# Transformer block: sparse attention, gated recurrence and squared-ReLU MLP

A Trainium2 kernel in raw Bass, and a series of changes to it. Each change is traced through the code, then its result is given.

The kernel runs one transformer block over 1024 tokens in eight chunks of 128: norm, input projection, sparse attention, a gated recurrence with per-chunk decay sums, output projection and a squared-ReLU MLP. PE does transposes and matmuls, with the fp32 operands of the large projections split into high and low parts and multiplied in three passes. ACT does exponentials, logarithms, squares and PSUM copies, DVE does reductions, scans and elementwise work, Pool prepares buffers, and SP carries loads and the final stores. Many buffers are placed at explicit SBUF offsets, and later phases overlay the bytes of earlier ones. Engines are ordered by counting semaphores, such as `o_free`, `bc_done`, `rows_low` and `res_out`, whose counts run on across loops and phases.

## The inputs

The reference program's inputs, by name, type and shape:

~~~text
x: float32 [1, 1024, 1024]
attn_norm: float32 [1, 1024]
w_in: float32 [1, 1024, 3352]
q_norm: float32 [1, 64]
k_norm: float32 [1, 64]
cmp_pe_k: float32 [1, 32, 64]
cmp_w1_k: float32 [1, 2048, 128]
cmp_w2_k: float32 [1, 128, 64]
cmp_pe_v: float32 [1, 32, 64]
cmp_w1_v: float32 [1, 2048, 128]
cmp_w2_v: float32 [1, 128, 64]
nsa_out_norm: float32 [1, 512]
hgrn_lb: float32 [2, 512]
hgrn_out_norm: float32 [1, 128]
w_out: float32 [1, 1024, 1024]
mlp_norm: float32 [1, 1024]
w_mlp_in: float32 [1, 1024, 4096]
w_mlp_out: float32 [1, 4096, 1024]
~~~

## The kernel

This version passes the check below. Parts that the changes do not touch are left out, as marked.

~~~python
import numpy as np
import concourse.bass as bass
from concourse import mybir
F32 = mybir.dt.float32
F32R = mybir.dt.float32r
BF16 = mybir.dt.bfloat16
I32 = mybir.dt.int32
ALU = mybir.AluOpType
ACT = mybir.ActivationFunctionType
AX = mybir.AxisListType.X
P = 128
S = 1024
D = 1024
NT = S // P
KC = D // P
NH, NG, DK = 8, 2, 64
HPG = NH // NG
CMP_LEN, CMP_STRIDE = 32, 16
NCMP = (S - CMP_LEN) // CMP_STRIDE + 1
NCP = NCMP + 1
CMP_STEPS = CMP_LEN // 2
WIN_T = 512 // P
HH = 4
FF = 4096
BW = 512
EPS = 1e-6
NEG = -1e30
Q0, KC0, VC0, KS0, VS0, KW0, VW0, GT0 = 0, 512, 640, 768, 896, 1024, 1152, 1280
NSAW = 1304
HQ0, HI0 = NSAW, NSAW + 1024
NHEADCOL = KW0 // DK + NG
TAIL = NSAW - 2 * BW
LEVELS = [64, 32, 16, 8, 4, 2, 1]
NF = FF // BW
def as_bf16(a):
    return np.ascontiguousarray((a.view(np.uint32) >> 16).astype(np.uint16))
# ... lines 37 to 60 left out
    def __init__(self, sem):
        self.sem, self.base, self.n = sem, 0, 0
    def mark(self, ins):
        self.n += 1
        return ins.then_inc(self.sem, 1)
    def now(self):
        return self.base + self.n
    def wait(self, eng):
        eng.wait_ge(self.sem, self.now())
    def enter(self, trip, per):
        self.start, self.per = self.base + self.n, per
        self.base, self.n = trip * per + self.start, 0
    def leave(self, trips):
        assert self.n == self.per, (self.n, self.per)
        self.base, self.n = self.start + trips * self.per, 0
class Items:
# ... lines 77 to 116 left out
    def place(self):
        last = [-1] * S_BANKS
        self.banks, self.before = [], []
        for j, (kind, _, _, tiles) in enumerate(self.items):
            choices = [[b] for b in range(S_BANKS)] if len(tiles) <= 4 else [[b, b + 1] for b in range(S_BANKS - 1)]
            mine = min(choices, key=lambda c: (any(self.output_near(last[b], j) for b in c), max(last[b] for b in c)))
            self.banks.append(mine)
            self.before.append([last[b] for b in mine if last[b] >= 0])
            for b in mine:
                last[b] = j
    def output_near(self, u, j):
        near = u >= 0 and self.items[u][0] == "cmp" and j < u + AHEAD + 3
        return near
    def pair(self, j):
        hh, k = divmod(j, self.per_head)
        return NT * hh + (k - 1) // 2
    def pair_end(self, n):
        return (NT + 1) * (n // NT) + 2 + n % NT
    def _prep(self, hh):
        self.prep[hh] = [len(self.groups), len(self.groups) + 1]
        for half in range(2):
            self.groups.append(dict(item=None, hh=hh, half=half, n=4))
PREP_AT = 9
PT_SLOTS = 10
P_SLOTS = 4
AHEAD = 3
S_BANKS = 4
T_BANK = 4
O_BANK = 6
D_SLOTS, E_SLOTS, X_SLOTS = 4, 3, 4
A_BANKS = (0, 1, 5, 6)
def program(nc, x, attn_norm, w_in, q_norm, k_norm, cmp_pe_k, cmp_w1_k, cmp_w2_k, cmp_pe_v, cmp_w1_v,
# ... lines 149 to 152 left out
    def sb(name, shape, dt, offset=None):
        if offset is None:
            n = 2 if dt == BF16 else 4
            for k in shape[1:]:
                n *= k
            n = (n + 31) // 32 * 32
            offset = at["small"]
            at["small"] += n
        return nc.alloc_sbuf_tensor_at(name, list(shape), dt, offset=base + offset)
    HT_H = sb("hT_high", [P, KC, S], F32R, 0)
    HT_L = sb("hT_low", [P, KC, S], F32R, 32768)
    RING = 4
# ... lines 165 to 167 left out
    NSA_AT, FM_AT, HV_AT = 90112, 131840, 164608
# ... lines 169 to 179 left out
    w1 = sb("cmp_w1", [P, 2, CMP_STEPS, P], F32, HV_AT)
    pairs = sb("cmp_tokens", [P, 2, NG, S // 2 + CMP_STEPS], F32, HV_AT + 16384)
    KS_H = sb("k_high", [P, 2, NG, S], F32R, 0)
    KS_L = sb("k_low", [P, 2, NG, S], F32R, 16384)
    QT = sb("q_stack", [P, 2, S], F32R, 32768)
    probs = sb("probs", [P, P_SLOTS, S], F32, 65536)
    pT = sb("probs_T", [P, PT_SLOTS, BW], F32, 40960)
    masks = sb("masks", [P, 3 * P], BF16, 61440)
    cmask = sb("cmask", [P, NT * NCP], BF16, 62464)
    cdiff = sb("cmp_diff", [P, BW], F32, 81920)
    stage = sb("stage", [P, 2, NT, 2, DK], F32)
    hk = sb("hgrn_k", [P, NT, BW], F32, 0)
    hlf = sb("hgrn_logf", [P, 4, 2 * BW], F32, 16384)
    hE = sb("hgrn_exp", [P, E_SLOTS, BW], F32, 16384)
    hK0 = sb("hgrn_k0", [P, BW], F32, 22528)
    hX = sb("hgrn_kq", [P, X_SLOTS, BW], F32, 24576)
    hD = sb("hgrn_diff", [P, D_SLOTS, BW], F32, 32768)
    tree = sb("tree_masks", [P, len(LEVELS) + 1, P], I32, 40960)
    hA = sb("hgrn_A", [P, BW], F32, 45056)
    hQe = sb("hgrn_qe", [P, BW], F32, 47104)
    hKd = sb("hgrn_kend", [P, BW], F32, 49152)
    hKT = sb("hgrn_kendT", [P, BW], F32, 51200)
    hst = sb("hgrn_state", [P, BW], F32, 53248)
    hDe = sb("hgrn_dend", [P, BW], F32, 55296)
    hEe = sb("hgrn_eend", [P, 2, BW], F32, 57344)
    hone = sb("hgrn_reset", [P, 2 * BW], F32, 61440)
    x1 = sb("x1", [P, NT, D], F32, FM_AT)
    row2 = sb("mixed_rows", [P, 2, D], F32, 197376)
    h1_H = sb("hidden_high", [P, 4, S], F32R, NSA_AT)
    h1_L = sb("hidden_low", [P, 4, S], F32R, NSA_AT + 16384)
    relu = sb("relu", [P, 4, BW], F32, HV_AT)
    relu2 = sb("relu_squared", [P, 4, BW], F32, HV_AT + 8192)
    junk2 = sb("squares2", [P, 2, D], F32, HV_AT + 16384)
    gain2 = sb("mlp_gain", [P, D], F32, HV_AT + 24576)
    rope = sb("rope", [P, NT, 16], F32)
    eye = sb("eye", [P, P], F32)
    qg = sb("q_gain", [P, DK], F32)
    kg = sb("k_gain", [P, DK], F32)
    gates = sb("gates", [P, NT, 24], F32)
    valid = sb("valid", [P, NT], F32)
    ssq, rs_a, rs_t, rstd = (sb(n, [P, 64], F32) for n in ("sums_of_squares", "rsqrt_a", "rsqrt_t", "rstd"))
    eps = sb("eps", [P, 1], F32)
    pe_sb = sb("pe_rows", [CMP_STEPS, 2, P], F32, 197376)
    lb_rows = sb("lb_rows", [2 * HH, P], F32, 197376 + 1024)
    negmax = sb("negmax", [P, 34], F32, 63488)
    rsums = sb("row_sums", [P, 2, NT, 2], F32, 63648)
    coef = sb("coef", [P, 2, NT, 2], F32, 63776)
    cmx = sb("cmp_max", [P, 3, NT], F32, 63904)
    cbias = sb("cmp_bias", [P, 2], F32)
    lb = sb("lb", [P, 6, HH], F32)
    w2 = sb("cmp_w2", [P, 2, 2, DK], F32)
    kc_H = sb("cmp_k_high", [P, NG, NCP], F32R)
    kc_L = sb("cmp_k_low", [P, NG, NCP], F32R)
    vc = sb("cmp_v", [P, 2, NG, DK], F32)
    assert base + at["small"] <= nc.sbuf_usable_end, (base, at["small"], nc.sbuf_usable_end)
    ps = nc.alloc_psum_tensor("ps", [P, 8, BW], F32)
    ps_bf = None
    def sem(name):
        return nc.alloc_semaphore(name)
# ... lines 239 to 244 left out
    w_used = sem("w_used")
    sums_ready = sem("sums_ready")
    logs_ready = sem("logs_ready")
    root_ready = sem("root_ready")
    norm_step = sem("norm_step")
    rows_ready = sem("rows_ready")
    rowsT_done = sem("rowsT_done")
    rows_high = sem("rows_high")
    rows_low = sem("rows_low")
# ... lines 254 to 286 left out
    t_loaded = sem("tree_masks_loaded")
    fill_set = sem("hgrn_fill")
    ln_done = sem("hgrn_ln")
    k_done = sem("hgrn_one_minus_f")
    bc_done = sem("hgrn_sums")
# ... lines 292 to 325 left out
    NCONST = 12
    def stand_alone(eng):
        eng.sem_inc(waits_passed[eng is nc.vector])
    chunk_no = {"sp": 0, "pool": 0, "pe": 0}
    def load_chunk(eng, n, j, src, width=BW, first=False):
        if not first:
            eng.wait_ge(w_split, n + j - RING + 1)
        eng.dma_start(w_raw[:, j % RING, 0:width], src).then_inc(w_loaded[j % RING], 16)
    def split_chunk(eng, n, n4, j, width=BW, first=False):
        s = j % RING
        eng.wait_ge(w_loaded[s], (n4 + j // RING + 1) * 16)
        if not first:
            eng.wait_ge(w_used, n + j - RING + 1)
        stand_alone(eng)
        eng.tensor_copy(w_high[:, s, 0:width], w_raw[:, s, 0:width]).then_inc(w_highs, 1)
        eng.wait_ge(w_highs, n + j + 1)
        eng.tensor_tensor(w_low[:, s, 0:width], w_raw[:, s, 0:width],
                          w_high[:, s, 0:width].bitcast(F32), ALU.subtract).then_inc(w_split, 1)
    def three_passes(out_ap, a_hl, b_hl, first, last):
        ins = None
        for n, (i, j) in enumerate(((0, 0), (0, 1), (1, 0))):
            ins = nc.tensor.matmul(out_ap, a_hl[i], b_hl[j], start=first and n == 0, stop=last and n == 2)
        return ins
    def chunk_signals(ins, b, k, full):
        if b == 7:
            ins.then_inc(w_used, 1)
        elif k == KC - 1:
            ins.then_inc(full, 1)
    def rows_chunk(pe, n, j, width, full, bank_free=None):
        s, k = j % RING, j % KC
        pe.wait_ge(w_split, n + j + 1)
        for t in range(NT):
            if k == 0 and bank_free is not None:
                bank_free(t)
            a = [h[:, k, t * P:(t + 1) * P] for h in (HT_H, HT_L)]
            b = [w[:, s, 0:width] for w in (w_high, w_low)]
            chunk_signals(three_passes(ps[:, t, 0:width], a, b, k == 0, k == KC - 1), t, k, full)
    def cols_chunk(pe, n, j, full, bank_free=None):
        s, k = j % RING, j % KC
        pe.wait_ge(w_split, n + j + 1)
        for b in range(8):
            c, half = divmod(b, 2)
            if k == 0 and bank_free is not None:
                bank_free(b)
            a = [w[:, s, c * P:(c + 1) * P] for w in (w_high, w_low)]
            r = [h[:, k, half * BW:(half + 1) * BW] for h in (HT_H, HT_L)]
            chunk_signals(three_passes(ps[:, b, :], a, r, k == 0, k == KC - 1), b, k, full)
    def transpose_rows(pe, r, t, src):
        pe.wait_ge(rows_ready, NT * r + t + 1)
        for j in range(2):
            n = 2 * t + j
            if n >= 4:
                pe.wait_ge(rows_low, 16 * r + n - 3)
            for q in range(4):
                c = 4 * j + q
                ins = nc.tensor.transpose(ps[:, n % 4, q * P:(q + 1) * P], src[:, t % 2, c * P:(c + 1) * P], eye[:])
            ins.then_inc(rowsT_done, 1)
    def hT_slice(h, j, t):
        return h[:, 4 * j:4 * j + 4, t * P:(t + 1) * P]
    def bank4(b):
        return ps[:, b, :].rearrange("p (q c) -> p q c", q=4)
    def high_half(act, r, n, j, t):
        act.wait_ge(rowsT_done, 16 * r + n + 1)
        nc.scalar.activation(hT_slice(HT_H, j, t), bank4(n % 4), ACT.Copy).then_inc(rows_high, 1)
    def low_half(dve, r, n, j, t):
        dve.wait_ge(rows_high, 16 * r + n + 1)
        nc.vector.tensor_tensor(hT_slice(HT_L, j, t), bank4(n % 4), hT_slice(HT_H, j, t).bitcast(F32),
                                ALU.subtract).then_inc(rows_low, 1)
    def high_rows(act, r, t):
        for j in range(2):
            high_half(act, r, 2 * t + j, j, t)
    def low_rows(dve, r, t):
        for j in range(2):
            low_half(dve, r, 2 * t + j, j, t)
# ... lines 400 to 402 left out
    head_bufs = [b[:, :, 0:NHEADCOL] for b in (hsum, hrs_a, hrs_t, hrstd)]
    def cols_of(a, b):
        return [x[:, a:b] for x in norm_bufs]
    def root_act(act, bufs, width):
        sums, _, log, root = bufs
        n = roots["act"] = roots["act"] + 1
        act.activation(log, sums, ACT.Ln, bias=eps[:, 0:1], scale=1.0 / width).then_inc(logs_ready, 1)
        act.wait_ge(logs_ready, n)
        act.activation(root, log, ACT.Exp, scale=-0.5).then_inc(root_ready, 1)
    def root_dve(dve, bufs, width):
        n = roots["dve"] = roots["dve"] + 1
        dve.wait_ge(root_ready, n)
        sums, a, t, r = bufs
        vnorm.mark(dve.tensor_scalar(a, sums, 1.0 / width, EPS, ALU.mult, ALU.add))
        vnorm.mark(dve.tensor_tensor(t, r, r, ALU.mult))
        vnorm.wait(dve)
        vnorm.mark(dve.tensor_tensor(t, t, a, ALU.mult))
        vnorm.wait(dve)
        vnorm.mark(dve.tensor_scalar(t, t, -0.5, 1.5, ALU.mult, ALU.add))
        vnorm.wait(dve)
        vnorm.mark(dve.tensor_tensor(r, r, t, ALU.mult))
        vnorm.wait(dve)
    hid2 = nsa[:, 0, KC0:KC0 + 2 * P]
    hid_e = nsa[:, 1, KC0:KC0 + P].rearrange("p (g n) -> p g n", g=NG)[:, :, 0:NCMP]
    CW = NCMP + 2
    hid_all = [ps[:, 5 + kv, 0:NG * CW].rearrange("p (g n) -> p g n", g=NG) for kv in range(2)]
    hid_ps = [h[:, :, 0:NCMP] for h in hid_all]
    def pair_tokens(eng_copy, kv, b):
        for g in range(NG):
            for a in range(2):
                eng_copy(pairs[a * DK:(a + 1) * DK, kv, g, b * BW // 2:(b + 1) * BW // 2],
                         ps[g * DK:(g + 1) * DK, 1 + 2 * kv + b, a:BW:2]).then_inc(tok_pairs[b], 1)
    it = Items()
    def key_stack(tensor, m):
        return tensor[:, m // 4, (m // 2) % 2, (m % 2) * BW:(m % 2 + 1) * BW]
    def stack_half(pe, m, slot, half):
        for q in range(4):
            ins = nc.tensor.transpose(ps[:, T_BANK + m % 2, q * P:(q + 1) * P],
                                      stage[:, slot, 4 * half + q, :, :].rearrange("p a d -> p (a d)"), eye[:])
        ins.then_inc(t_full, 1)
    def scores_view(j):
        w = len(it.items[j][3]) * P
        b = it.banks[j]
        return ps[:, b[0], 0:w] if w <= BW else ps[:, b[0]:b[0] + 2, 0:w // 2]
    def pt_free(eng, m, ib):
        n = it.groups[m]["ptn"] - PT_SLOTS
        if n >= 0:
            old = [u for u in it.groups if u.get("ptn") == n][0]
            eng.wait_ge(pv_done, ib + (old["item"] + 1))
    def tree_halves(ap, b):
        v = ap.rearrange("p (n c) -> p n c", c=2 * b)
        return v[:, :, 0:b], v[:, :, b:2 * b]
    def per_head(ap):
        return ap.rearrange("p (h t) -> p h t", h=HH)
# ... lines 457 to 461 left out
    W_OUT_AT = 8 * len(blocks)
    MLP_AT = W_OUT_AT + 16
    with nc.Block() as block:
        @block.sync
        def _(sp):
# ... lines 467 to 486 left out
            for blk in range(2):
                for k in range(KC):
                    if blk == 0 and k == RING:
                        sp.wait_ge(st_ready, NT + 1)
                        for t in range(NT):
                            sp.dma_start(x1[:, t, :], x[0, t * P:(t + 1) * P, :]).then_inc(x2_loaded, 16)
                    load_chunk(sp, W_OUT_AT, blk * KC + k, w_out[0, k * P:(k + 1) * P, blk * BW:(blk + 1) * BW])
            sp.wait_ge(rows_ready, 2 * NT)
            sp.dma_start(gain2[:], mlp_norm[0].partition_broadcast(P)).then_inc(g2_loaded, 16)
            with sp.Fori(0, NF) as i:
                for j in range(KC):
                    load_chunk(sp, i * 16 + MLP_AT, j, w_mlp_in[0, j * P:(j + 1) * P, bass.ds(i * BW, BW)])
                for j in range(KC):
                    half, fc = divmod(j, 4)
                    load_chunk(sp, i * 16 + MLP_AT, KC + j,
                               w_mlp_out[0, bass.ds(i * BW + fc * P, P), half * BW:(half + 1) * BW])
            for t in range(NT):
                sp.wait_ge(res_out, 16 * (NF + 1) - NT + t + 1)
                sp.dma_start(out[0, t * P:(t + 1) * P, :], x1[:, t, :]).then_inc(out_sent, 16)
            sp.wait_ge(out_sent, 16 * NT)
        @block.gpsimd
        def _(pool):
# ... lines 509 to 517 left out
            def stage_head(n, slot, src):
                pool.tensor_copy(stage[:, slot, :, :, :], src.unsqueeze(2).to_broadcast([P, NT, 2, DK])).then_inc(stage_ready, 1)
# ... lines 520 to 523 left out
                col = (KS0, KW0)[n // 2] + (n % 2) * DK
                stage_head(n, n % 2, nsa[:, :, col:col + DK])
            with pool.Fori(0, NG) as g:
                with pool.Fori(0, 2) as pr:
                    for hh in range(2):
                        done = it.prep[hh][1] + 1
                        per = -(-(2 * len(it.groups) + done + 2 - 2 * hh) // 3)
                        pool.wait_ge(t_full, (g * 2 + pr) * per + (6 + 2 * hh))
                        stand_alone(pool)
                        stage_head(None, hh, nsa[:, :, bass.ds(g * 256 + pr * 128 + hh * DK, DK)])
            pool.wait_ge(o_free, 72)
            pool.memset(hone[:], 1.0).then_inc(fill_set, 1)
            pool.wait_ge(fill_set, 1)
            pool.memset(hone[:].rearrange("p (n t) -> p n t", t=P)[:, :, 0:1], 0.0).then_inc(fill_set, 1)
            for n in range(4):
                f2 = fm[:, 1, 2 * n:2 * n + 2, :, :].rearrange("p c h t -> p (c h t)")
                pool.tensor_scalar(hk[:, 2 * n:2 * n + 2, :].rearrange("p c x -> p (c x)"), f2, -1.0, 1.0,
                                   ALU.mult, ALU.add).then_inc(k_done, 1)
            pool.wait_ge(bc_done, 4)
            with pool.Fori(0, NT) as c:
                bc = fm[:, 1, bass.ds(c, 1), :, :].rearrange("p a h t -> p (a h t)")
                k_c = hk[:, bass.ds(c, 1), :].rearrange("p a x -> p (a x)")
                for n, b in enumerate(LEVELS):
                    if n >= D_SLOTS:
                        pool.wait_ge(e_ready, c * 7 + (n - D_SLOTS + 1))
# ... lines 549 to 565 left out
        def _(act):
# ... lines 567 to 576 left out
            for g in range(2):
                for t in range(4 * g, 4 * g + 4):
                    act.wait_ge(x_loaded[t], 16)
                    act.activation(junk[:, t % 2, :], x_in[:, t, :], ACT.Square, accum_out=ssq[:, t:t + 1])\
                        .then_inc(sums_ready, 1)
                    act.wait_ge(sums_ready, t + 1)
                root_act(act, cols_of(4 * g, 4 * g + 4), D)
                if g:
                    for t in range(4):
# ... lines 586 to 588 left out
            def evacuate(b, blk, dst, func=ACT.Copy):
                if b < 7:
                    act.wait_ge(proj_full, blk * 7 + b + 1)
                else:
                    act.wait_ge(w_used, (blk + 1) * KC)
                act.activation(dst, ps[:, b, 0:dst.shape[-1]] if len(dst.shape) == 2 else
                               ps[:, b, :].rearrange("p (c t) -> p c t", t=P), func).then_inc(proj_out, 1)
            for t in range(NT):
# ... lines 597 to 600 left out
            for t in range(NT):
                if t >= 2:
                    act.wait_ge(sq_summed, t - 1)
                else:
                    act.wait_ge(proj_out, 24)
                act.activation(sq[:, t % 2, :], nsa[:, t, 0:NHEADCOL * DK], ACT.Square).then_inc(sq_ready, 1)
            act.activation(gates[:, :, :], nsa[:, :, GT0:NSAW], ACT.Sigmoid).then_inc(gates_done, 1)
            act.wait_ge(sq_summed, NT)
# ... lines 609 to 642 left out
            def att_act(g, pr):
                i = g * 2 + pr
                tb, ab, ib = i * len(it.groups) + 8, i * it.n_act + 8, i * len(it.items)
                def prep(hh):
                    for half, m in enumerate(it.prep[hh]):
                        act.wait_ge(t_full, tb + (m + 1))
                        act.activation(QT[:, hh, half * BW:(half + 1) * BW], ps[:, T_BANK + m % 2, :], ACT.Copy).then_inc(t_act, 1)
                def exponentials(j):
                    kind, hh, t, tiles = it.items[j]
                    act.wait_ge(max_done, ib + (j + 1))
                    act.wait_ge(t_full, tb + (it.of[j - P_SLOTS][-1] + 1 if j >= P_SLOTS else 0))
                    if kind == "cmp":
                        act.activation(probs[:, j % P_SLOTS, 0:BW], cdiff[:], ACT.Exp).then_inc(exp_done, 1)
# ... lines 656 to 663 left out
                    act.activation(o, sv, ACT.Exp, bias=negmax[:, j:j + 1],
                                   accum_out=rsums[:, hh, t, int(kind == "win"):int(kind == "win") + 1]).then_inc(exp_done, 1)
                prep(0)
                exponentials(0)
# ... lines 668 to 673 left out
                            act.wait_ge(t_full, tb + (m + 1))
                            pt_free(act, m, ib)
                            n = it.groups[m]["n"] * P
                            act.activation(pT[:, it.groups[m]["pt"], 0:n], ps[:, T_BANK + m % 2, 0:n], ACT.Copy).then_inc(t_act, 1)
                    if j + 2 < len(it.items):
                        exponentials(j + 2)
            with act.Fori(0, NG) as g:
                with act.Fori(0, 2) as pr:
                    att_act(g, pr)
            act.wait_ge(o_free, 72)
            for n in range(4):
                f2 = fm[:, 1, 2 * n:2 * n + 2, :, :].rearrange("p c h t -> p (c h t)")
                act.activation(hlf[:, n, :], f2, ACT.Ln).then_inc(ln_done, 1)
            for t in range(NT):
                if t >= 2:
                    act.wait_ge(ysum_ready, t - 1)
                act.activation(junk_mix[t % 2], nsa[:, t, 0:BW], ACT.Square, accum_out=ssq[:, t:t + 1]).then_inc(ysum_ready, 1)
            act.wait_ge(ysum_ready, NT)
            root_act(act, cols_of(0, NT), BW)
            with act.Fori(0, NT) as c:
                bc = fm[:, 1, bass.ds(c, 1), :, :].rearrange("p a h t -> p (a h t)")
                for n, b in enumerate(LEVELS):
                    act.wait_ge(d_ready, c * 7 + (n + 1))
                    if n >= E_SLOTS:
                        act.wait_ge(x_ready, c * 14 + 2 * (n - E_SLOTS + 1))
# ... lines 699 to 702 left out
                act.activation(hK0[:], hk[:, bass.ds(c, 1), :].rearrange("p a x -> p (a x)"), ACT.Copy).then_inc(k0_ready, 1)
                act.wait_ge(de_ready, c + 1)
                act.activation(hEe[:, 1, :], hDe[:], ACT.Exp).then_inc(ee_ready, 1)
                act.activation(hEe[:, 0, :], bc, ACT.Exp).then_inc(eb_ready, 1)
                act.wait_ge(KT_full, c + 1)
                act.activation(hKT[:], ps[:, 3, :], ACT.Copy).then_inc(KT_ready, 1)
                act.wait_ge(st_full, c + 1)
                act.activation(hv[:, 0, bass.ds(c, 1), :].rearrange("p a x -> p (a x)"), ps[:, 2, :], ACT.Copy)\
                    .then_inc(ho_out, 1)
            act.wait_ge(st_ready, NT + 1)
            act.wait_ge(ho_out, NT)
            for g in range(2):
                for t in range(4 * g, 4 * g + 4):
                    for h in range(HH):
                        n = NT + HH * t + h
                        if n >= NT + 2:
                            act.wait_ge(ysum_ready, n - 1)
                        act.activation(junk_mix[n % 2][:, 0:P], hv[:, 0, t, h * P:(h + 1) * P], ACT.Square,
                                       accum_out=ssq[:, n:n + 1]).then_inc(ysum_ready, 1)
                act.wait_ge(ysum_ready, NT + 4 * HH * (g + 1))
                root_act(act, cols_of(NT + 4 * HH * g, NT + 4 * HH * (g + 1)), P)
                for n in range(4 * g, 4 * g + (4 if g == 0 else 12)):
                    high_half(act, 1, n, *divmod(n, NT))
            for g in range(2):
                for t in range(4 * g, 4 * g + 4):
                    act.wait_ge(res_out, NT + t + 1)
                    if t >= 2:
                        act.wait_ge(sum2_ready, t - 1)
                    act.activation(junk2[:, t % 2, :], x1[:, t, :], ACT.Square, accum_out=ssq[:, 48 + t:49 + t]).then_inc(sum2_ready, 1)
                act.wait_ge(sum2_ready, 4 * (g + 1))
                root_act(act, cols_of(48 + 4 * g, 52 + 4 * g), D)
            for t in range(NT):
                high_rows(act, 2, t)
            with act.Fori(0, NF) as i:
                def high(b):
                    act.wait_ge(sqd, i * 8 + (b + 1))
                    c, half = divmod(b, 2)
                    act.activation(h1_H[:, c, half * BW:(half + 1) * BW], relu2[:, b % 4, :], ACT.Copy).then_inc(h_high, 1)
                for b in range(8):
                    if b < 7:
                        act.wait_ge(m1_full, i * 7 + (b + 1))
                    else:
                        act.wait_ge(w_used, i * 16 + (MLP_AT + KC))
                    act.activation(relu[:, b % 4, :], ps[:, b, :], ACT.Relu).then_inc(m1_out, 1)
# ... lines 747 to 750 left out
        def _(dve):
            dve.wait_ge(c_loaded, 16 * NCONST)
            def rows(t):
                if t >= 2:
                    dve.wait_ge(rowsT_done, 2 * (t - 1))
                dve.scalar_tensor_tensor(row[:, t % 2, :], x_in[:, t, :], rstd[:, t:t + 1], gain_row[:],
                                         ALU.mult, ALU.mult).then_inc(rows_ready, 1)
            for g in range(2):
                root_dve(dve, cols_of(4 * g, 4 * g + 4), D)
                for t in range(4 * g, 4 * g + 4):
                    rows(t)
                    if t:
                        low_rows(dve, 0, t - 1)
            low_rows(dve, 0, NT - 1)
            for t in range(NT):
                dve.wait_ge(sq_ready, t + 1)
                dve.tensor_reduce(hsum[:, t, 0:NHEADCOL],
                                  sq[:, t % 2, :].rearrange("p (h d) -> p h d", d=DK), AX, ALU.add).then_inc(sq_summed, 1)
            st = Steps(prep_step)
            st.mark(dve.tensor_scalar(qg[:], qg[:], DK ** -0.5, None, ALU.mult))
            dve.wait_ge(gates_done, 1)
            g0 = gates[:, :, :].rearrange("p t (h b) -> p t h b", b=3)[:, :, :, 0]
            st.mark(dve.tensor_tensor(g0, g0, valid[:].unsqueeze(2).to_broadcast([P, NT, NH]), ALU.mult))
            root_dve(dve, head_bufs, DK)
            with dve.Fori(0, NT) as t:
                st.enter(t, 16)
# ... lines 777 to 788 left out
                for part in range(2):
                    if part == 0:
                        ra, rb = qv[:, :, 0:8], qv[:, :, 8:16]
                        co, si = (rope[:, bass.ds(t, 1), 8 * i:8 * i + 8].to_broadcast([P, NH, 8]) for i in range(2))
                        tm = [rtmp[:, i, 0:64].rearrange("p (h e) -> p h e", e=8) for i in range(4)]
                    else:
                        ra, rb = kv[:, :, :, 0:8], kv[:, :, :, 8:16]
                        co, si = (rope[:, bass.ds(t, 1), 8 * i:8 * i + 8].unsqueeze(1).to_broadcast([P, 3, NG, 8]) for i in range(2))
# ... lines 797 to 800 left out
                    st.mark(dve.tensor_tensor(ra, tm[0], tm[1], ALU.subtract))
                    st.mark(dve.tensor_tensor(rb, tm[2], tm[3], ALU.add))
                st.wait(dve)
            st.leave(NT)
# ... lines 805 to 823 left out
            for kv in range(2):
# ... lines 825 to 828 left out
                for a in range(2):
                    ins = dve.scalar_tensor_tensor(hid2.rearrange("p (g a n) -> p g a n", g=NG, a=2)[:, :, a, 0:NCMP],
                                                   hid_ps[kv], cbias[:, kv:kv + 1], hid_e, ALU.add, ALU.mult)
                    ins.then_inc(hid_ready, 1) if a else hs.mark(ins)
                if kv == 0:
                    dve.wait_ge(cmp_high, 1)
# ... lines 835 to 844 left out
            def att_dve(g, pr):
                i = g * 2 + pr
                tb, ab, vb, ib = i * len(it.groups) + 8, i * it.n_act + 8, i * it.n_dve + 8, i * len(it.items)
                def prep(hh):
                    for half, m in enumerate(it.prep[hh]):
                        dve.wait_ge(t_act, ab + it.groups[m]["act_after"])
                        q = QT[DK:P, hh, half * BW:(half + 1) * BW]
                        dve.tensor_tensor(q, ps[DK:P, T_BANK + m % 2, :], q.bitcast(F32), ALU.subtract).then_inc(t_dve, 1)
                def maximum(j):
                    kind, hh, t, tiles = it.items[j]
                    dve.wait_ge(qk_done, ib + (j + 1))
                    if kind != "cmp":
                        sv = scores_view(j)
                        dve.tensor_reduce(negmax[:, j:j + 1], sv, AX if len(sv.shape) == 2 else mybir.AxisListType.XY,
                                          ALU.max, negate=True).then_inc(max_done, 1)
                        return
# ... lines 861 to 865 left out
                def finalize(j):
# ... lines 867 to 891 left out
                    o_bank = O_BANK + it.pair(j) % 2
                    at_.mark(dve.scalar_tensor_tensor(y, ps[:, o_bank, 0:DK], coef[:, hh, t, 0:1], y, ALU.mult, ALU.add))
                    at_.wait(dve)
                    dve.scalar_tensor_tensor(y, ps[:, o_bank, DK:2 * DK], coef[:, hh, t, 1:2], y, ALU.mult, ALU.add)\
                        .then_inc(o_free, 1)
                prep(0)
                maximum(0)
                maximum(1)
                for j in range(len(it.items)):
# ... lines 901 to 905 left out
                    if kind == "cmp":
                        dve.wait_ge(exp_done, ib + (j + 1))
                        dve.tensor_reduce(cmx[:, 1, :], probs[:, j % P_SLOTS, 0:BW].rearrange("p (t n) -> p t n", n=NCP),
                                          AX, ALU.add).then_inc(csum_done, 1)
                    for m in it.of[j]:
                        if it.groups[m]["dve"]:
                            dve.wait_ge(t_full, tb + (m + 1))
                            pt_free(dve, m, ib)
                            n = it.groups[m]["n"] * P
                            dve.tensor_copy(pT[:, it.groups[m]["pt"], 0:n], ps[:, T_BANK + m % 2, 0:n]).then_inc(t_dve, 1)
                    if j >= 2:
                        if it.items[j - 2][0] == "cmp":
                            dve.wait_ge(csum_done, i * 2 + (it.items[j - 2][1] + 1))
                        finalize(j - 2)
                finalize(len(it.items) - 1)
            with dve.Fori(0, NG) as g:
                with dve.Fori(0, 2) as pr:
                    at_.enter(g * 2 + pr, 2 * (3 + 3 * NT))
                    att_dve(g, pr)
            at_.leave(4)
            dve.wait_ge(fill_set, 2)
            dve.wait_ge(t_full, 8 + 4 * len(it.groups))
            dve.memset(hA[:], 0.0)
            dve.memset(hst[:], 0.0).then_inc(st_ready, 1)
            for n in range(4):
                f2 = fm[:, 1, 2 * n:2 * n + 2, :, :].rearrange("p c h t -> p (c h t)")
                dve.wait_ge(ln_done, n + 1)
                dve.wait_ge(k_done, n + 1)
                dve.tensor_tensor_scan(f2, hone[:], hlf[:, n, :], 0.0, ALU.mult, ALU.add).then_inc(bc_done, 1)
            dve.wait_ge(bc_done, 4)
            dve.wait_ge(t_loaded, 16)
            root_dve(dve, cols_of(0, NT), BW)
            dve.wait_ge(g_loaded, 32)
            sst, mx = Steps(st_step), Steps(mix_step)
            with dve.Fori(0, NT) as c:
                sst.enter(c, HH - 1)
                mx.enter(c, 2)
                q_c = fm[:, 0, bass.ds(c, 1), :, :].rearrange("p a h t -> p (a h t)")
                k_c = hk[:, bass.ds(c, 1), :].rearrange("p a x -> p (a x)")
                def merge(u):
                    dve.wait_ge(A_full, c * 8 + (u + 1))
                    if u:
                        dve.wait_ge(A_merged, c * 8 + u)
                    stand_alone(dve)
                    dve.copy_predicated(per_head(hA[:]), tree[:, u, :].unsqueeze(1).to_broadcast([P, HH, P]),
                                        per_head(ps[:, A_BANKS[u % len(A_BANKS)], :])).then_inc(A_merged, 1)
                for n, b in enumerate(LEVELS):
                    dve.wait_ge(e_half, c * 7 + (n + 1))
                    if n >= X_SLOTS:
                        dve.wait_ge(A_full, c * 8 + (n - X_SLOTS + 1))
                    x_, e_ = tree_halves(hX[:, n % X_SLOTS, :], b), tree_halves(hE[:, n % E_SLOTS, :], b)
                    dve.tensor_tensor(x_[1], tree_halves(q_c, b)[1], e_[1], ALU.mult).then_inc(x_ready, 1)
                    dve.wait_ge(e_ready, c * 7 + (n + 1))
# ... lines 959 to 967 left out
                y = nsa[:, bass.ds(c, 1), 0:BW].rearrange("p a x -> p (a x)")
                mx.mark(dve.scalar_tensor_tensor(y, y, rstd[:, bass.ds(c, 1)], ngain, ALU.mult, ALU.mult))
                dve.wait_ge(st_full, c + 1)
                for h in range(HH):
                    cols = slice(h * P, (h + 1) * P)
                    ins = dve.scalar_tensor_tensor(hst[:, cols], hst[:, cols], hEe[:, 0, (h + 1) * P - 1:(h + 1) * P],
                                                   ps[:, 4, cols], ALU.mult, ALU.add)
                    ins.then_inc(st_ready, 1) if h == HH - 1 else sst.mark(ins)
            sst.leave(NT)
            mx.leave(NT)
            mx.wait(dve)
            for g in range(2):
                root_dve(dve, cols_of(NT + 4 * HH * g, NT + 4 * HH * (g + 1)), P)
                for t in range(4 * g, 4 * g + 4):
                    o = hv[:, 0, t, :]
                    mx.mark(dve.tensor_tensor(per_head(o), per_head(o), rstd[:, NT + HH * t:NT + HH * (t + 1)].unsqueeze(2)
                                              .to_broadcast([P, HH, P]), ALU.mult))
                    low_half(dve, 1, t, 0, t)
                    mx.wait(dve)
                    dve.tensor_tensor(o, o, hv[:, 1, t, :], ALU.mult).then_inc(rows_ready, 1)
            for t in range(NT):
                low_half(dve, 1, NT + t, 1, t)
            def add_banks(full, count, used, half):
                for t in range(NT):
                    if t < 7:
                        dve.wait_ge(full, count + (t + 1))
                    else:
                        dve.wait_ge(w_used, used)
                    xs = x1[:, t, half * BW:(half + 1) * BW]
                    dve.tensor_tensor(xs, ps[:, t, :], xs, ALU.add).then_inc(res_out, 1)
            dve.wait_ge(x2_loaded, 16 * NT)
            for half in range(2):
                add_banks(wo_full, 7 * half, W_OUT_AT + KC * (half + 1), half)
            dve.wait_ge(g2_loaded, 16)
            for g in range(2):
                root_dve(dve, cols_of(48 + 4 * g, 52 + 4 * g), D)
                for t in range(4 * g, 4 * g + 4):
                    if t < 2:
                        dve.wait_ge(rowsT_done, 32)
                    else:
                        dve.wait_ge(rowsT_done, 32 + 2 * (t - 1))
                    dve.scalar_tensor_tensor(row2[:, t % 2, :], x1[:, t, :], rstd[:, 48 + t:49 + t], gain2[:],
                                             ALU.mult, ALU.mult).then_inc(rows_ready, 1)
                    if t:
                        low_rows(dve, 2, t - 1)
            low_rows(dve, 2, NT - 1)
            with dve.Fori(0, NF) as i:
                def low(b):
                    dve.wait_ge(h_high, i * 8 + (b + 1))
                    c, half = divmod(b, 2)
                    cols = slice(half * BW, (half + 1) * BW)
                    dve.tensor_tensor(h1_L[:, c, cols], relu2[:, b % 4, :], h1_H[:, c, cols].bitcast(F32), ALU.subtract)\
                        .then_inc(h_low, 1)
                for b in range(8):
                    dve.wait_ge(m1_out, i * 8 + (b + 1))
                    dve.tensor_tensor(relu2[:, b % 4, :], relu[:, b % 4, :], relu[:, b % 4, :], ALU.mult).then_inc(sqd, 1)
                    if b:
# ... lines 1025 to 1029 left out
        def _(pe):
# ... lines 1031 to 1033 left out
            def compress_pe(pe):
# ... lines 1035 to 1055 left out
                for kv in range(2):
                    pe.wait_ge(hid_ready, kv + 1)
                    h2 = hid2.rearrange("p (g a n) -> p g a n", g=NG, a=2)
                    if kv == 0:
                        nc.tensor.matmul(ps[:, 0, 0:P].rearrange("p (g n) -> p g n", g=NG), w2[:, 0, :, :].rearrange("p a d -> p (a d)"),
                                         h2[:, :, 0, :], start=True, stop=True).then_inc(cmp_full, 1)
                    else:
                        for g in range(NG):
                            ins = nc.tensor.matmul(ps[:, 7, g * DK:(g + 1) * DK], h2[:, g, :, :].rearrange("p a n -> p (a n)"),
# ... lines 1065 to 1071 left out
            def freed(blk):
                return lambda b: pe.wait_ge(proj_out, (blk - 1) * 8 + (b + 1))
# ... lines 1074 to 1095 left out
                def bank_free(m):
                    if m < 2:
                        pe.wait_ge(t_act, ab)
                        pe.wait_ge(t_dve, vb)
                        return
                    u = it.groups[m - 2]
                    if u["act"]:
                        pe.wait_ge(t_act, ab + u["act_after"])
                    if u["dve"]:
                        pe.wait_ge(t_dve, vb + u["dve_after"])
                def prep(hh):
                    pe.wait_ge(stage_ready, i * 2 + (4 + hh + 1))
                    for half, m in enumerate(it.prep[hh]):
                        bank_free(m)
                        stack_half(pe, m, hh, half)
# ... lines 1111 to 1149 left out
                def transposes(j):
                    pe.wait_ge(exp_done, ib + (j + 1))
                    for m in it.of[j]:
                        bank_free(m)
                        u = it.groups[m]
                        for q in range(u["n"]):
                            ins = nc.tensor.transpose(ps[:, T_BANK + m % 2, q * P:(q + 1) * P],
                                                      probs[:, j % P_SLOTS, (u["first"] + q) * P:(u["first"] + q + 1) * P], eye[:])
                        ins.then_inc(t_full, 1)
# ... lines 1159 to 1194 left out
            with pe.Fori(0, NG) as g:
                with pe.Fori(0, 2) as pr:
                    att_pe(g, pr)
            pe.wait_ge(bc_done, 4)
            with pe.Fori(0, NT) as c:
                def product(u, lhs, rhs):
                    for h in range(HH):
                        ins = nc.tensor.matmul(ps[:, A_BANKS[u % len(A_BANKS)], h * P:(h + 1) * P], lhs(h), rhs(h),
                                               start=True, stop=True)
                    ins.then_inc(A_full, 1)
# ... lines 1205 to 1233 left out
            for n in range(2 * NT):
                j, t = divmod(n, NT)
                if j:
                    pe.wait_ge(rows_ready, NT + t + 1)
                if n >= 4:
                    pe.wait_ge(rows_low, 16 + n - 3)
                for q in range(4):
                    src = hv[:, 0, t, q * P:(q + 1) * P] if j else nsa[:, t, q * P:(q + 1) * P]
                    ins = nc.tensor.transpose(ps[:, n % 4, q * P:(q + 1) * P], src, eye[:])
                ins.then_inc(rowsT_done, 1)
            pe.wait_ge(rows_low, 32)
            for j in range(16):
                rows_chunk(pe, W_OUT_AT, j, BW, wo_full,
                           (lambda b: pe.wait_ge(res_out, b + 1)) if j >= KC else None)
            pe.wait_ge(res_out, 16)
            for t in range(NT):
                transpose_rows(pe, 2, t, row2)
            pe.wait_ge(rows_low, 48)
            with pe.Fori(0, NF) as i:
                n = i * 16 + MLP_AT
                for j in range(KC):
                    cols_chunk(pe, n, j, m1_full, lambda b: pe.wait_ge(res_out, i * 16 + (8 + b + 1)))
                for j in range(KC):
                    half, fc = divmod(j, 4)
# ... lines 1258 to 1261 left out
                    for t in range(NT):
                        if fc == 0:
                            if half == 0:
                                pe.wait_ge(m1_out, i * 8 + (t + 1))
                            else:
                                pe.wait_ge(res_out, i * 16 + (16 + t + 1))
                        a = [h[:, fc, t * P:(t + 1) * P] for h in (h1_H, h1_L)]
                        r = [w[:, s_, :] for w in (w_high, w_low)]
# ... lines 1270 to 1274 left out
_INS = ["x", "attn_norm", "w_in", "q_norm", "k_norm", "cmp_pe_k", "cmp_w1_k", "cmp_w2_k", "cmp_pe_v", "cmp_w1_v",
        "cmp_w2_v", "nsa_out_norm", "hgrn_lb", "hgrn_out_norm", "w_out", "mlp_norm", "w_mlp_in", "w_mlp_out"]
def kernel(**inputs):
# ... lines 1278 to 1285 left out
    for name, a in data.items():
        arrays[f"in_{name}_dram"] = a
        args.append(nc.dram_tensor(f"in_{name}_dram", a.shape, _mybir.dt.from_np(a.dtype), kind="ExternalInput").ap())
    out = nc.dram_tensor("out_0_dram", (1, S, D), _mybir.dt.float32, kind="ExternalOutput").ap()
# ... lines 1290 to 1293 left out
~~~

## The check

Each version is built for the chip and then run in the instruction-level simulator with its race detector on. The run must end, and the outputs must be finite and agree with the reference within bounds. A version can fail by a data race (a PSUM bank conflict among them), a semaphore race, a deadlock, NaN or inf, wrong values, a read of memory that it has not written, or a refusal by the build. The simulator fills memory that was never written with NaN and refuses most reads of bytes that still belong to an earlier tile.

## Change 1, to the kernel above

~~~diff
--- before.py
+++ after.py
@@ -931,7 +931,7 @@
                 f2 = fm[:, 1, 2 * n:2 * n + 2, :, :].rearrange("p c h t -> p (c h t)")
                 dve.wait_ge(ln_done, n + 1)
                 dve.wait_ge(k_done, n + 1)
-                dve.tensor_tensor_scan(f2, hone[:], hlf[:, n, :], 0.0, ALU.mult, ALU.add).then_inc(bc_done, 1)
+                dve.tensor_tensor_scan(f2, hone[:], hlf[:, n % 2, :], 0.0, ALU.mult, ALU.add).then_inc(bc_done, 1)
             dve.wait_ge(bc_done, 4)
             dve.wait_ge(t_loaded, 16)
             root_dve(dve, cols_of(0, NT), BW)
~~~

The four `tensor_tensor_scan` calls now read `hlf` slot `n % 2` instead of slot `n`. Two things are to be checked: whether the slot each scan reads holds the `Ln` of the same `f2` block, and whether the `ln_done` wait at `n + 1` covers the last write to that slot before the scan reads it.

ACT writes `hlf[:, n, :]`, so slot `n` holds the `Ln` of block `n`, and a block is chunks `2 * n` and `2 * n + 1` of `fm[:, 1]`. The scans now read slots 0, 1, 0, 1. Scans 0 and 1 take their own blocks. Scan 2 takes the logarithms of chunks 0 and 1 and writes their running sums into the `f2` of chunks 4 and 5; scan 3 does the same from chunks 2 and 3 into chunks 6 and 7. Slots 2 and 3 are filled and never read.

Each scan waits for `ln_done` at `n + 1`. Slots 0 and 1 are written by the first two `Ln` calls on ACT's strict FIFO queue, and no later call rewrites them. The bytes are therefore written and settled when read: no race, no unwritten memory, and every semaphore count is met.

The chunk loop takes `bc` from `fm[:, 1]`. Tokens 512 to 1023 thus decay by the sums of tokens 0 to 511, while `hk` still comes from their own gates. The run ends with finite, wrong output.

Verdict: it gives wrong values.

Result: the version gave wrong values.

~~~text
output 0 (1, 1024, 1024): relative error 2.846e-02 (under 2e-2 is asked for); farthest at (0, 963, 52): -18.45825958251953 for 20.38196563720703
~~~

## Change 2, to the kernel above

~~~diff
--- before.py
+++ after.py
@@ -189,7 +189,7 @@
     cdiff = sb("cmp_diff", [P, BW], F32, 81920)
     stage = sb("stage", [P, 2, NT, 2, DK], F32)
     hk = sb("hgrn_k", [P, NT, BW], F32, 0)
-    hlf = sb("hgrn_logf", [P, 4, 2 * BW], F32, 16384)
+    hlf = sb("hgrn_logf", [P, 2, 2 * BW], F32, 16384)
     hE = sb("hgrn_exp", [P, E_SLOTS, BW], F32, 16384)
     hK0 = sb("hgrn_k0", [P, BW], F32, 22528)
     hX = sb("hgrn_kq", [P, X_SLOTS, BW], F32, 24576)
@@ -533,6 +533,8 @@
                         stage_head(None, hh, nsa[:, :, bass.ds(g * 256 + pr * 128 + hh * DK, DK)])
             pool.wait_ge(o_free, 72)
             pool.memset(hone[:], 1.0).then_inc(fill_set, 1)
+            pool.memset(hA[:], 0.0).then_inc(fill_set, 1)
+            pool.memset(hX[:, :, :], 0.0).then_inc(fill_set, 1)
             pool.wait_ge(fill_set, 1)
             pool.memset(hone[:].rearrange("p (n t) -> p n t", t=P)[:, :, 0:1], 0.0).then_inc(fill_set, 1)
             for n in range(4):
@@ -683,7 +685,9 @@
             act.wait_ge(o_free, 72)
             for n in range(4):
                 f2 = fm[:, 1, 2 * n:2 * n + 2, :, :].rearrange("p c h t -> p (c h t)")
-                act.activation(hlf[:, n, :], f2, ACT.Ln).then_inc(ln_done, 1)
+                if n >= 2:
+                    act.wait_ge(bc_done, n - 1)
+                act.activation(hlf[:, n % 2, :], f2, ACT.Ln).then_inc(ln_done, 1)
             for t in range(NT):
                 if t >= 2:
                     act.wait_ge(ysum_ready, t - 1)
@@ -923,15 +927,14 @@
                     at_.enter(g * 2 + pr, 2 * (3 + 3 * NT))
                     att_dve(g, pr)
             at_.leave(4)
-            dve.wait_ge(fill_set, 2)
+            dve.wait_ge(fill_set, 4)
             dve.wait_ge(t_full, 8 + 4 * len(it.groups))
-            dve.memset(hA[:], 0.0)
             dve.memset(hst[:], 0.0).then_inc(st_ready, 1)
             for n in range(4):
                 f2 = fm[:, 1, 2 * n:2 * n + 2, :, :].rearrange("p c h t -> p (c h t)")
                 dve.wait_ge(ln_done, n + 1)
                 dve.wait_ge(k_done, n + 1)
-                dve.tensor_tensor_scan(f2, hone[:], hlf[:, n, :], 0.0, ALU.mult, ALU.add).then_inc(bc_done, 1)
+                dve.tensor_tensor_scan(f2, hone[:], hlf[:, n % 2, :], 0.0, ALU.mult, ALU.add).then_inc(bc_done, 1)
             dve.wait_ge(bc_done, 4)
             dve.wait_ge(t_loaded, 16)
             root_dve(dve, cols_of(0, NT), BW)
~~~

`hlf` shrinks to two alternating slots guarded by `bc_done`, and Pool now zeroes `hA`, in place of DVE, and `hX`, with DVE waiting for `fill_set` at 4. Two things are to be checked: whether the bytes under `hA` and `hX` have no remaining reader or writer once `o_free` reaches 72, and whether `bc_done` at `n - 1` orders each `hlf` rewrite after the scan of that slot.

`pair_end(15)` is 18, so four attention trips bring `o_free` to 72 at DVE's last accumulate. `hX` is bytes 24576 to 32768, the upper half of `KS_L`; `hA` is 45056 to 47104, slot 2 of `pT`. Scores from `KS_L` and products from `pT` are what those accumulates consume, and the Trainium skill (PSUM — Partial Sum Buffer) states that matmuls complete in program order, so nothing still reads either. The new `hlf` ends at 24576 and `tree` at 45056, where `hX` and `hA` begin.

Pool adds to `fill_set` four times: `hone`, `hA`, `hX`, reset columns. Its FIFO makes the first increment `hone`'s, so `pool.wait_ge(fill_set, 1)` keeps its meaning, and DVE's wait at 4 covers all four before it uses them.

`Ln` 2 waits for `bc_done` at 1 and `Ln` 3 at 2: scan 0 has left slot 0, scan 1 slot 1. Those scans need `ln_done` and `k_done` of 1 and 2, given without any `bc_done` wait, so no circle forms. Scans 2 and 3 wait for `ln_done` 3 and 4, the rewrites.

Verdict: it passes the check.

Result: the version passed the check.

## Change 3, to the kernel above

~~~diff
--- before.py
+++ after.py
@@ -218,6 +218,7 @@
     gates = sb("gates", [P, NT, 24], F32)
     valid = sb("valid", [P, NT], F32)
     ssq, rs_a, rs_t, rstd = (sb(n, [P, 64], F32) for n in ("sums_of_squares", "rsqrt_a", "rsqrt_t", "rstd"))
+    ssq2 = sb("sums_of_halves", [P, 2, NT], F32)
     eps = sb("eps", [P, 1], F32)
     pe_sb = sb("pe_rows", [CMP_STEPS, 2, P], F32, 197376)
     lb_rows = sb("lb_rows", [2 * HH, P], F32, 197376 + 1024)
@@ -712,6 +713,8 @@
             act.wait_ge(st_ready, NT + 1)
             act.wait_ge(ho_out, NT)
             for g in range(2):
+                for n in range(4 * g, 4 * g + 4):
+                    high_half(act, 1, n, 0, n)
                 for t in range(4 * g, 4 * g + 4):
                     for h in range(HH):
                         n = NT + HH * t + h
@@ -721,16 +724,20 @@
                                        accum_out=ssq[:, n:n + 1]).then_inc(ysum_ready, 1)
                 act.wait_ge(ysum_ready, NT + 4 * HH * (g + 1))
                 root_act(act, cols_of(NT + 4 * HH * g, NT + 4 * HH * (g + 1)), P)
-                for n in range(4 * g, 4 * g + (4 if g == 0 else 12)):
-                    high_half(act, 1, n, *divmod(n, NT))
-            for g in range(2):
-                for t in range(4 * g, 4 * g + 4):
-                    act.wait_ge(res_out, NT + t + 1)
-                    if t >= 2:
-                        act.wait_ge(sum2_ready, t - 1)
-                    act.activation(junk2[:, t % 2, :], x1[:, t, :], ACT.Square, accum_out=ssq[:, 48 + t:49 + t]).then_inc(sum2_ready, 1)
-                act.wait_ge(sum2_ready, 4 * (g + 1))
-                root_act(act, cols_of(48 + 4 * g, 52 + 4 * g), D)
+            for t in range(NT):
+                high_half(act, 1, NT + t, 1, t)
+            for half in range(2):
+                for t in range(NT):
+                    n = NT * half + t
+                    act.wait_ge(res_out, n + 1)
+                    if n >= 2:
+                        act.wait_ge(sum2_ready, n - 1)
+                    act.activation(junk2[:, t % 2, 0:BW], x1[:, t, half * BW:(half + 1) * BW], ACT.Square,
+                                   accum_out=ssq2[:, half, t:t + 1]).then_inc(sum2_ready, 1)
+                    if half and t % 4 == 3:
+                        g = t // 4
+                        act.wait_ge(sums_ready, NT + g + 1)
+                        root_act(act, cols_of(48 + 4 * g, 52 + 4 * g), D)
             for t in range(NT):
                 high_rows(act, 2, t)
             with act.Fori(0, NF) as i:
@@ -977,12 +984,13 @@
             mx.leave(NT)
             mx.wait(dve)
             for g in range(2):
+                for t in range(4 * g, 4 * g + 4):
+                    low_half(dve, 1, t, 0, t)
                 root_dve(dve, cols_of(NT + 4 * HH * g, NT + 4 * HH * (g + 1)), P)
                 for t in range(4 * g, 4 * g + 4):
                     o = hv[:, 0, t, :]
                     mx.mark(dve.tensor_tensor(per_head(o), per_head(o), rstd[:, NT + HH * t:NT + HH * (t + 1)].unsqueeze(2)
                                               .to_broadcast([P, HH, P]), ALU.mult))
-                    low_half(dve, 1, t, 0, t)
                     mx.wait(dve)
                     dve.tensor_tensor(o, o, hv[:, 1, t, :], ALU.mult).then_inc(rows_ready, 1)
             for t in range(NT):
@@ -1000,16 +1008,19 @@
                 add_banks(wo_full, 7 * half, W_OUT_AT + KC * (half + 1), half)
             dve.wait_ge(g2_loaded, 16)
             for g in range(2):
+                dve.wait_ge(sum2_ready, NT + 4 * (g + 1))
+                four = slice(4 * g, 4 * g + 4)
+                dve.tensor_tensor(ssq[:, 48 + 4 * g:52 + 4 * g], ssq2[:, 0, four], ssq2[:, 1, four], ALU.add).then_inc(sums_ready, 1)
                 root_dve(dve, cols_of(48 + 4 * g, 52 + 4 * g), D)
-                for t in range(4 * g, 4 * g + 4):
-                    if t < 2:
-                        dve.wait_ge(rowsT_done, 32)
-                    else:
-                        dve.wait_ge(rowsT_done, 32 + 2 * (t - 1))
-                    dve.scalar_tensor_tensor(row2[:, t % 2, :], x1[:, t, :], rstd[:, 48 + t:49 + t], gain2[:],
-                                             ALU.mult, ALU.mult).then_inc(rows_ready, 1)
-                    if t:
-                        low_rows(dve, 2, t - 1)
+            for t in range(NT):
+                if t < 2:
+                    dve.wait_ge(rowsT_done, 32)
+                else:
+                    dve.wait_ge(rowsT_done, 32 + 2 * (t - 1))
+                dve.scalar_tensor_tensor(row2[:, t % 2, :], x1[:, t, :], rstd[:, 48 + t:49 + t], gain2[:],
+                                         ALU.mult, ALU.mult).then_inc(rows_ready, 1)
+                if t:
+                    low_rows(dve, 2, t - 1)
             low_rows(dve, 2, NT - 1)
             with dve.Fori(0, NF) as i:
                 def low(b):
~~~

The first-half `high_half` and `low_half` calls move ahead of the per-head norm, and MLP row sums are taken per half into `ssq2`, then added by DVE. Two things are to be checked: whether the `rows_high`, `rows_low` and `rowsT_done` waits can all be met in the new order, and whether `sum2_ready` and `sums_ready` order `ssq2`, the add and `root_act`.

PE transposes 0 to 7 read `nsa` and need no `rows_ready`; from 4 on, transpose n waits for `rows_low` at `16 + n - 3`, which is low n - 4. ACT and DVE both take the halves in the order 0-3, 4-7, 8-15. Transposes 0-3 give `rowsT_done` 17 to 20, highs 0-3 follow, and lows 0-3 bring `rows_low` to 20, freeing transposes 4-7. Transpose 8 needs low 4 and `rows_ready` 9, the first group's first row; transpose 12 needs low 8, which rests on transpose 8. Every wait looks backwards.

Square `n = NT * half + t` waits for `res_out` at `n + 1`, the add of that very half row. ACT's queue is strict FIFO (the Trainium skill, PSUM — Partial Sum Buffer), so `sum2_ready` at 12 and 16 means both halves of columns 0-3, then 4-7. DVE's adds raise `sums_ready` from the first norm's 8 to 9 and 10, exactly what ACT awaits before each `root_act`. `root_dve` waits for `root_ready`, which follows ACT's read of the finished sums.

Verdict: it passes the check.

Result: the version passed the check.

## Change 4, on top of change 3

~~~diff
--- before.py
+++ after.py
@@ -713,8 +713,6 @@
             act.wait_ge(st_ready, NT + 1)
             act.wait_ge(ho_out, NT)
             for g in range(2):
-                for n in range(4 * g, 4 * g + 4):
-                    high_half(act, 1, n, 0, n)
                 for t in range(4 * g, 4 * g + 4):
                     for h in range(HH):
                         n = NT + HH * t + h
@@ -724,8 +722,8 @@
                                        accum_out=ssq[:, n:n + 1]).then_inc(ysum_ready, 1)
                 act.wait_ge(ysum_ready, NT + 4 * HH * (g + 1))
                 root_act(act, cols_of(NT + 4 * HH * g, NT + 4 * HH * (g + 1)), P)
-            for t in range(NT):
-                high_half(act, 1, NT + t, 1, t)
+                for n in range(4 * g, 4 * g + (4 if g == 0 else 12)):
+                    high_half(act, 1, n, *divmod(n, NT))
             for half in range(2):
                 for t in range(NT):
                     n = NT * half + t
@@ -734,10 +732,8 @@
                         act.wait_ge(sum2_ready, n - 1)
                     act.activation(junk2[:, t % 2, 0:BW], x1[:, t, half * BW:(half + 1) * BW], ACT.Square,
                                    accum_out=ssq2[:, half, t:t + 1]).then_inc(sum2_ready, 1)
-                    if half and t % 4 == 3:
-                        g = t // 4
-                        act.wait_ge(sums_ready, NT + g + 1)
-                        root_act(act, cols_of(48 + 4 * g, 52 + 4 * g), D)
+            act.wait_ge(sums_ready, NT + 1)
+            root_act(act, cols_of(48, 48 + NT), D)
             for t in range(NT):
                 high_rows(act, 2, t)
             with act.Fori(0, NF) as i:
@@ -984,13 +980,12 @@
             mx.leave(NT)
             mx.wait(dve)
             for g in range(2):
-                for t in range(4 * g, 4 * g + 4):
-                    low_half(dve, 1, t, 0, t)
                 root_dve(dve, cols_of(NT + 4 * HH * g, NT + 4 * HH * (g + 1)), P)
                 for t in range(4 * g, 4 * g + 4):
                     o = hv[:, 0, t, :]
                     mx.mark(dve.tensor_tensor(per_head(o), per_head(o), rstd[:, NT + HH * t:NT + HH * (t + 1)].unsqueeze(2)
                                               .to_broadcast([P, HH, P]), ALU.mult))
+                    low_half(dve, 1, t, 0, t)
                     mx.wait(dve)
                     dve.tensor_tensor(o, o, hv[:, 1, t, :], ALU.mult).then_inc(rows_ready, 1)
             for t in range(NT):
@@ -1007,11 +1002,9 @@
             for half in range(2):
                 add_banks(wo_full, 7 * half, W_OUT_AT + KC * (half + 1), half)
             dve.wait_ge(g2_loaded, 16)
-            for g in range(2):
-                dve.wait_ge(sum2_ready, NT + 4 * (g + 1))
-                four = slice(4 * g, 4 * g + 4)
-                dve.tensor_tensor(ssq[:, 48 + 4 * g:52 + 4 * g], ssq2[:, 0, four], ssq2[:, 1, four], ALU.add).then_inc(sums_ready, 1)
-                root_dve(dve, cols_of(48 + 4 * g, 52 + 4 * g), D)
+            dve.wait_ge(sum2_ready, 2 * NT)
+            dve.tensor_tensor(ssq[:, 48:48 + NT], ssq2[:, 0, :], ssq2[:, 1, :], ALU.add).then_inc(sums_ready, 1)
+            root_dve(dve, cols_of(48, 48 + NT), D)
             for t in range(NT):
                 if t < 2:
                     dve.wait_ge(rowsT_done, 32)
~~~

The `high_half` and `low_half` calls return to their places around the per-head norm, and the two MLP-norm `root_act`/`root_dve` groups become one over `NT` columns. Two things are to be checked: whether `sum2_ready` at `2 * NT` and `sums_ready` at `NT + 1` order the `ssq2` sums, the add and `root_act`, and whether the restored order satisfies the `rowsT_done` and `rows_low` waits.

ACT's 16 squares each wait for `res_out` at `n + 1` and increment `sum2_ready`, so 16 is `2 * NT`: both halves of all eight rows are in `ssq2` when DVE adds. The squares depend on nothing after the adds of `add_banks`, which precede DVE's wait. The single add raises `sums_ready` from the first norm's 8 to 9, which is `NT + 1`, and only then does `root_act` read columns 48 to 55. `root_dve` waits for `root_ready`, which ACT gives after that read, so DVE too sees finished sums. Each side makes one call here, and the root counters stay equal.

ACT now runs squares 0-3, root, highs 0-3, squares 4-7, root, highs 4-15. DVE follows each root with product, low t and final product. High 0 needs transpose 0, which waits for no low; low 0 brings `rows_low` to 17 and frees transpose 4, hence high 4. Transpose 8 needs `rows_ready` 9 and `rows_low` 21: the row of `t = 0` and low 4. Transpose 12 needs 25, low 8, whose high rests on transpose 8. No wait looks forward.

Verdict: it passes the check.

Result: the version passed the check.

## Change 5, on top of change 2

~~~diff
--- before.py
+++ after.py
@@ -927,8 +927,9 @@
                     at_.enter(g * 2 + pr, 2 * (3 + 3 * NT))
                     att_dve(g, pr)
             at_.leave(4)
-            dve.wait_ge(fill_set, 4)
+            dve.wait_ge(fill_set, 2)
             dve.wait_ge(t_full, 8 + 4 * len(it.groups))
+            dve.memset(hA[:], 0.0)
             dve.memset(hst[:], 0.0).then_inc(st_ready, 1)
             for n in range(4):
                 f2 = fm[:, 1, 2 * n:2 * n + 2, :, :].rearrange("p c h t -> p (c h t)")
~~~

DVE again zeroes `hA` itself, and its wait on `fill_set` drops from 4 to 2, while the Pool memsets stay. Two things are to be checked: whether the DVE memset of `hA` is ordered after the Pool memset of it, and whether Pool's writes to the reset columns of `hone` and to `hX` are ordered before DVE's first use of those buffers.

Pool's increments of `fill_set` come in the order `hone`, `hA`, `hX`, reset columns. The Trainium skill (GPSIMD Engine Reference) states that each Q7 core begins an instruction after its share of the one in front, and that an instruction completes when all eight cores are done. Completions therefore follow issue order, and `fill_set` at 2 means that the `hone` and `hA` memsets have landed. `dve.memset(hA[:], 0.0)` comes after that wait, so the two writes of `hA` are ordered, and both store zero.

The memsets of `hX` and of the reset columns bring the count to 3 and 4, which this wait no longer covers. Before scan 0, however, DVE executes `dve.wait_ge(k_done, n + 1)` with `n` of 0. The first `k_done` increment belongs to a `pool.tensor_scalar` that Pool issues after both memsets, and by the same completion order they have landed.

Scan 0 is DVE's first reader of `hone`. DVE writes `hX` in the chunk loop, after all four scans. Each first use thus follows Pool's last write.

Verdict: it passes the check.

Result: the version passed the check.
